# A change to a kernel

A Trainium2 kernel in raw Bass. Each change is traced through the code before it is run; then its result is given, and at the end why.

## The inputs

From the reference program:

~~~python
D_MODEL = 1024
BATCH = 1
SEQ = 512
DEPTH = 1
MEM_LEN = 256
EPS = 1e-6
NSA_HEADS = 8
NSA_KV_GROUPS = 2
NSA_HEAD_DIM = 128
CMP_BLOCK = 32
CMP_STRIDE = 16
CMP_HIDDEN = 256
SEL_BLOCK = 64
N_SELECT = 16
WINDOW = 512
Q_BLOCK = 128
ROPE_THETA = 500000.0
ROT_DIM = NSA_HEAD_DIM // 4
RET_HEADS = 4
RET_QK_DIM = 64
RET_V_DIM = 128
RET_CHUNK = 128
RET_THETA = 10000.0
MEM_HEADS = 4
MEM_HEAD_DIM = 128
NSA_WIDTH = NSA_HEADS * NSA_HEAD_DIM
RET_WIDTH = RET_HEADS * RET_V_DIM
MEM_WIDTH = MEM_HEADS * MEM_HEAD_DIM
MIX_WIDTH = NSA_WIDTH + RET_WIDTH + MEM_WIDTH
NSA_KV_WIDTH = NSA_KV_GROUPS * NSA_HEAD_DIM
IN_SPLITS = (NSA_WIDTH, 3 * 2 * NSA_KV_WIDTH, 3 * NSA_HEADS, RET_HEADS * RET_QK_DIM,
             RET_HEADS * RET_QK_DIM, RET_WIDTH, MEM_WIDTH, MIX_WIDTH)
IN_WIDTH = 6168
kernel_name = "hymba_nsa_retention_memory_layer"
_drawn_inputs = setup_inputs
def setup_inputs(seed: int = 0) -> dict:
    key = jax.random.key(seed)
    ks = jax.random.split(key, 20)
    f32 = jnp.float32
    def w(k, shape, fan_in):
        return jax.random.normal(k, shape, f32) * (fan_in ** -0.5)
    def gain(k, shape):
        return 1.0 + 0.05 * jax.random.normal(k, shape, f32)
    x = jax.random.normal(ks[0], (BATCH, SEQ, D_MODEL), f32)
    mem = jax.random.normal(ks[1], (BATCH, MEM_LEN, D_MODEL), f32)
    offsets = jax.random.randint(ks[2], (BATCH, 1), 0, 1024, dtype=jnp.int32)
    positions = (offsets + jnp.arange(SEQ, dtype=jnp.int32)[None, :]).astype(jnp.int32)
    L = DEPTH
    return {
        "x": x,
        "mem": mem,
        "positions": positions,
        "norm_pre": gain(ks[3], (L, D_MODEL)),
        "w_in": w(ks[4], (L, D_MODEL, IN_WIDTH), D_MODEL),
        "cmp_pos_k": 0.1 * jax.random.normal(ks[5], (L, CMP_BLOCK, NSA_HEAD_DIM), f32),
        "cmp_w1_k": w(ks[6], (L, CMP_BLOCK * NSA_HEAD_DIM, CMP_HIDDEN), CMP_BLOCK * NSA_HEAD_DIM),
        "cmp_w2_k": w(ks[7], (L, CMP_HIDDEN, NSA_HEAD_DIM), CMP_HIDDEN),
        "cmp_pos_v": 0.1 * jax.random.normal(ks[8], (L, CMP_BLOCK, NSA_HEAD_DIM), f32),
        "cmp_w1_v": w(ks[9], (L, CMP_BLOCK * NSA_HEAD_DIM, CMP_HIDDEN), CMP_BLOCK * NSA_HEAD_DIM),
        "cmp_w2_v": w(ks[10], (L, CMP_HIDDEN, NSA_HEAD_DIM), CMP_HIDDEN),
        "ret_gn": gain(ks[11], (L, RET_WIDTH)),
        "mem_norm": gain(ks[12], (L, D_MODEL)),
        "w_mem_kv": w(ks[13], (L, D_MODEL, 2 * MEM_WIDTH), D_MODEL),
        "w_out": w(ks[14], (L, MIX_WIDTH, D_MODEL), MIX_WIDTH),
        "norm_post": gain(ks[15], (L, D_MODEL)),
    }
def setup_inputs(seed=0):
    import zlib
    import numpy as np
    out = dict(_drawn_inputs(seed))
    spreads = {}
    factors = {'cmp_pos_k': 64.0,
     'mem_norm': 8.0,
     'cmp_w1_k': 6.692,
     'cmp_w2_k': 6.772,
     'cmp_pos_v': 8.0,
     'cmp_w1_v': 2.682,
     'ret_gn': 8.0}
    for name, (base, spread) in spreads.items():
        noise = np.random.default_rng([zlib.crc32(name.encode()), seed]).standard_normal(out[name].shape)
        drawn = base * np.exp(spread * noise) if base else spread * noise
        out[name] = __import__('jax').numpy.asarray(drawn.astype(out[name].dtype))
    for name, factor in factors.items():
        out[name] = (out[name] * factor).astype(out[name].dtype)
    return out
~~~

## The kernel

This version passes the check below. Parts that the changes do not touch are left out, as marked.

~~~python
import math
from contextlib import ExitStack
import numpy as np
import concourse.bass as bass
from concourse import mybir
F32 = mybir.dt.float32
F32R = mybir.dt.float32r
I32 = mybir.dt.int32
ACT = mybir.ActivationFunctionType
ALU = mybir.AluOpType
AX = mybir.AxisListType
P = 128
D = 1024
T = 512
MEM = 256
EPS = 1e-6
DH = 128
GROUPS, PER_GROUP = 2, 4
HEADS = GROUPS * PER_GROUP
RET_HEADS, RET_QK, RET_V = 4, 64, 128
MEM_HEADS = 4
# ... lines 22 to 25 left out
NSA_THETA, RET_THETA = 500000.0, 10000.0
SCALE = DH ** -0.5
NEG = -2.0 ** 100
KT = D // P
TT = T // P
MT = MEM // P
MIX_TILES = HEADS + RET_HEADS + MEM_HEADS
NSA0, RET0, MEM0 = 0, HEADS, HEADS + RET_HEADS
VP = 4
VC = 256
# ... lines 36 to 42 stand in the diff
BLK_N = GROUPS * N_CMP
BLK_W = CMP_BLOCK * BLK_N + (P - BLK_N)
OUT_ORDER = [*range(RET0, MIX_TILES), *range(NSA0, RET0)]
C_Q, C_KV, C_G = 0, HEADS * DH, HEADS * DH + 6 * GROUPS * DH
C_RQ = C_G + 3 * HEADS
C_RK = C_RQ + RET_HEADS * RET_QK
C_RV = C_RK + RET_HEADS * RET_QK
C_MQ = C_RV + RET_HEADS * RET_V
# ... lines 51 to 53 left out
S_GPRE, S_GMEM, S_GN = 0, KT, 2 * KT
S_FREQ = S_GN + RET_HEADS
S_POS = S_FREQ + 4
S_W2 = S_POS + 2 * CMP_BLOCK
S_COLS = S_W2 + 2 * 2 * DH
# ... lines 59 to 83 stand in the diff
    for p in range(GROUPS * TT * 2):
        s += [("pair", "att", p)]
        if p in fill:
            s += [("late", *fill[p])]
    s += [("pair", "flush", 0)]
    s += [("slab", "gate", NSA0 + h) for h in range(PER_GROUP, HEADS)]
    s += [("slab", "out", n) for n in range(MIX_TILES)]
    return s
SCHEDULE = schedule()
SLABS = [(kind, n) for what, kind, n in SCHEDULE if what in ("slab", "late")]
LATE = {after: slab[1:] for slab, after in zip(SCHEDULE, SCHEDULE[1:]) if slab[0] == "late"}
PAIRS = GROUPS * TT * 2
def pair_of(p):
    return p // (2 * TT), p // 2 % TT, 2 * (p % 2)
def parts_of_step(kind, n, hh):
    if kind == "flush":
        return [(PAIRS - 2, 1), (PAIRS - 1, 0), (PAIRS - 1, 1)][hh]
    p, part = (n - 2, 1) if hh == 0 else (n - 1, 0)
    return (p, part) if p >= 0 else None
def blocks_of_part(p, part):
    i = pair_of(p)[1]
    cut = (i + 1) // 2
# ... lines 106 to 109 left out
    for what, kind, n in SCHEDULE:
# ... lines 111 to 127 left out
PJ_KINDS = ("memk", "memq", "retq", "retk", "kc", "vc", "ks", "kw", "q", "gate")
def slab_words(kind):
    return SLAB if kind == "v" else D
def build(nc, x, mem, positions, small, gpost, w_proj, w_val, w_mem, w_cmp, w_out, out):
    ctx = ExitStack()
    with ctx:
        at = [16512]
        def sb(name, shape, dt=F32, offset=None):
            size = 4 * int(np.prod(shape[1:]))
            if offset is None:
                offset = at[0]
                at[0] += (size + 31) // 32 * 32
            return nc.alloc_sbuf_tensor_at(name, shape, dt, offset=offset)
# ... lines 141 to 149 stand in the diff
        keys_hi, keys_lo = (sb(f"keys_{p}", [P, GROUPS, KEYS], F32R) for p in ("hi", "lo"))
        v_hi, v_lo = (sb(f"v_{p}", [P, TT, 2 * VC], F32R) for p in ("hi", "lo"))
# ... lines 152 to 156 left out
        gates = sb("gates", [P, TT, 3 * HEADS])
        gate_t = sb("gate_t", [P, TT, GC])
        nsa_rot = sb("nsa_rot", [P, 2, T])
        sumsq = sb("sumsq", [P, 16])
# ... lines 161 to 171 left out
        q_at = region
# ... lines 173 to 182 left out
        x_nat = sb("x_nat", [P, TT, D], F32, mixed_at)
        mem_nat = sb("mem_nat", [P, MT, D], F32, mixed_at + TT * D * 4)
        square = sb("square", [P, D], F32, mixed_at + (TT + MT) * D * 4)
# ... lines 186 to 194 left out
        mk_hi = sb("mk_hi", [P, MEM_HEADS, MEM], F32R, keys_at)
        mk_lo = sb("mk_lo", [P, MEM_HEADS, MEM], F32R, keys_at + 4096)
        mv_hi = sb("mv_hi", [P, MT, T], F32R, keys_at + 8192)
        mv_lo = sb("mv_lo", [P, MT, T], F32R, keys_at + 12288)
        mprob = [sb(f"mprob{i}", [P, 2, MEM], F32, p_at + i * 2048) for i in range(2)]
        decay = sb("decay", [P, RET_HEADS, T], F32, mixed_at)
        decay_i = sb("decay_i", [P, T], I32, mixed_at + 16384)
        ret_v = sb("ret_v", [P, TT, RET_HEADS * RET_V], F32, mixed_at + 8192)
        ret_q = sb("ret_q", [P, RET_HEADS, T], F32, q_at)
        ret_k = sb("ret_k", [P, 2, T], F32, q_at + 8192)
        ret_rot = sb("ret_rot", [P, 2, T], F32, p_at + 12288)
        ret_z = sb("ret_z", [P, T], F32, q_at + 12288)
        inner = [sb(f"inner{i}", [P, 1280], F32, q_at + 16384 + i * 5120) for i in range(2)]
        ret_n = [sb(f"ret_n{i}", [P, TT, RET_V], F32, q_at + 26624 + i * 2048) for i in range(2)]
        masks_f = sb("masks_f", [P, TT * CMP_COLS + 2 * P], F32, p_at + 4096)
        z_cmp = sb("z_cmp", [P, 4, T], F32, p_at + 4096)
        blk = sb("blk", [P, BLK_W], F32, q_at)
        blk_hi = sb("blk_hi", [P, BLK_W], F32R, q_at + 8224)
# ... lines 213 to 220 stand in the diff
        y_sq = sb("y_sq", [P, D], F32, z_at)
        ps = ctx.enter_context(nc.psum_tensor("ps", [P, 8, 512], F32))
        S_, O_, PJ_, T_ = 0, 3, 4, 6
        ld_mem, ld_x, ld_par, ld_pos = sem("ld_mem"), sem("ld_x"), sem("ld_par"), sem("ld_pos")
        ld_res, ld_post = sem("ld_res"), sem("ld_post")
        slab_loaded = [sem(f"slab_loaded{i}") for i in range(RING)]
        slab_hi_ready, slab_lo_ready, slab_used = sem("slab_hi_ready"), sem("slab_lo_ready"), sem("slab_used")
        pool_step, act_step, dve_step = sem("pool_step"), sem("act_step"), sem("dve_step")
        consts_ready = sem("consts_ready")
        squares_done = sem("squares_done")
# ... lines 231 to 233 left out
        turned_mem, turned_x = sem("turned_mem"), sem("turned_x")
        mem_hi, x_hi, mem_lo, x_lo = sem("mem_hi"), sem("x_hi"), sem("mem_lo"), sem("x_lo")
# ... lines 236 to 248 left out
        z_done = sem("z_done")
# ... lines 250 to 253 left out
        mix_hi_ready, mix_ready = sem("mix_hi_ready"), sem("mix_ready")
        y_full, y_squared, y_meansq, y_rstd, y_ready, y_stored = (
            sem("y_full"), sem("y_squared"), sem("y_meansq"), sem("y_rstd"), sem("y_ready"),
# ... lines 257 to 265 stand in the diff
            e.wait_ge(t_drained[0], (uses + 1) // 2)
            if uses >= 2:
# ... lines 268 to 271 left out
        def gated_by(t):
            return [s for s in SLABS if s[0] == "gate"].index(("gate", t)) + 1
        def wait_head_out(e, t):
            if t >= MEM0:
                step = ("mem", "flush", 0) if t == MIX_TILES - 1 else ("mem", "att", 2 * (t - MEM0) + 2)
                e.wait_ge(o_drained, O_USED[step])
            elif t >= RET0:
                k = T_USED["ret", "turn", t - RET0] - 1
                e.wait_ge(t_drained[k % 2], k // 2 + 1)
            else:
                p = (t // PER_GROUP * TT + TT - 1) * 2 + t % PER_GROUP // 2
                e.wait_ge(o_drained, O_USED[("pair", "att", p + 2) if p + 2 < PAIRS else ("pair", "flush", 0)])
        RET_PROJ = [("retq", 0), ("retq", 1), ("retk", 0), ("retk", 1)]
        Z_ORDER = [s for s in SLABS if s[0] in ("retq", "retk", "ks", "kw", "q", "gate")]
# ... lines 286 to 288 left out
        Z_INDEX = {s: i for i, s in enumerate(Z_ORDER)}
# ... lines 290 to 306 left out
        def _(sp):
            sp.dma_start(mem_nat[:, :, :], mem.rearrange("(t p) d -> p t d", p=P)).then_inc(ld_mem, 16)
            sp.dma_start(par[:, :], small).then_inc(ld_par, 16)
            src = {}
            for i, s in enumerate([s for s in SLABS if s[0] in ("memq", "retq", "retk", "kc", "vc", "ks", "kw", "q", "gate")]):
                src[s] = w_proj[i]
            for v in range(2 * VP):
                src["v", v] = w_val[v]
            for h in range(MEM_HEADS):
                src["memk", h] = w_mem[h]
                src["memv", h] = w_mem[MEM_HEADS + h]
            for n in range(8):
                src["w1k", n] = w_cmp[n]
                src["w1v", n] = w_cmp[8 + n]
            for n in range(MIX_TILES):
                src["out", n] = w_out[n]
            for n, s in enumerate(SLABS):
                if s == ("out", 0):
                    sp.wait_ge(s_full, 2 * MEM_HEADS + 2 * PAIRS)
# ... lines 326 to 332 stand in the diff
                    sp.dma_start(x_nat[:, :, :], x.rearrange("(t p) d -> p t d", p=P)).then_inc(ld_x, 16)
            for t in range(TT):
                sp.wait_ge(y_ready, t + 1)
                sp.dma_start(out[t * P:(t + 1) * P, :], y_sb[t % 2][:, :]).then_inc(y_stored[t], 16)
            for t in range(TT):
                sp.wait_ge(y_stored[t], 16)
        @block.gpsimd
        def _(pool):
# ... lines 341 to 346 left out
            pool.affine_select(out=ident[:, :], in_=ident[:, :], compare_op=ALU.not_equal, fill=1.0, base=0,
# ... lines 348 to 367 left out
            pool.wait_ge(turned_x, KT)
# ... lines 369 to 371 left out
            pool.wait_ge(decay_exp, RET_HEADS)
# ... lines 373 to 375 left out
            for what, kind, n in SCHEDULE:
# ... lines 377 to 390 left out
                elif (what, kind) == ("ret", "values"):
# ... lines 392 to 395 left out
        def _(act):
# ... lines 397 to 403 left out
            def split():
                n = n_split[0]
                if n == len(SLABS):
# ... lines 407 to 414 stand in the diff
            t_marks = []
# ... lines 416 to 420 left out
            def turned_block(w):
# ... lines 422 to 425 left out
                act.activation(pt_hi[k % 2][:, 0:w], ps[:, T_ + k % 2, 0:w], ACT.Copy).then_inc(t_hi, 1)
            def head_out(dst, src):
                o_uses[0] += 1
                act.wait_ge(pv_done, pvs[0])
                act.activation(dst, src, ACT.Copy).then_inc(o_drained, 1)
# ... lines 431 to 442 left out
            def mem_out(u):
                h, half = u // 2, u % 2
                head_out(mixed[:, MEM0 + h, half * 2 * P:(half + 1) * 2 * P], ps[:, O_, 0:2 * P])
            def head_exps(p, hh):
# ... lines 447 to 459 left out
                act.activation(o[:, 0:CMP_COLS], flat[:, 224:256], ACT.Exp, bias=nbias[:, u % 2, 0:1], scale=SCALE,
                               accum_out=ssum[:, u % 2, 0:1])
# ... lines 462 to 475 left out
            def finish_rot():
# ... lines 477 to 484 left out
                act.activation(dst, src if kind == "q" else blocks_of(src), ACT.Copy).then_inc(rot_hi, 1)
            def take_z():
                k = z_uses[0]
                z_uses[0] += 1
                if k >= 2:
                    act.wait_ge(z_done, k - 1)
                return z[k % 2]
            def project(kind, n):
                if kind in ("memk", "memq"):
# ... lines 494 to 497 left out
                    act.activation(dst, src, ACT.Copy).then_inc(pj_hi, 1)
                elif kind == "memv" and n == 3:
                    wait_slab_used(act, "memv", 3)
                    act.activation(mv_hi[:, :, :], ps[:, S_:S_ + 2, :], ACT.Copy).then_inc(memv_hi, 1)
                elif kind == "v" and n % 2:
# ... lines 503 to 506 left out
                    if piece < 2:
                        act.activation(v_hi[:, :, piece * VC:(piece + 1) * VC], src[:, :, 0:VC], ACT.Copy).then_inc(val_copied, 1)
                    else:
                        act.activation(ret_v[:, :, (piece - 2) * VC:(piece - 1) * VC], src[:, :, 0:VC], ACT.Copy).then_inc(val_copied, 1)
# ... lines 511 to 513 left out
                elif kind in ("retq", "retk"):
                    wait_slab_used(act, kind, n)
                    t = take_z()
                    for b in range(4):
                        act.activation(t[32 * b:32 * b + 32, :], ps[32 * (b ^ 1):32 * (b ^ 1) + 32, pj_bank(kind, n), :],
                                       ACT.Copy).then_inc(ret_swapped, 1)
                elif kind in ("kc", "vc", "ks", "kw", "q"):
                    wait_slab_used(act, kind, n)
                    if kind in ("kc", "vc"):
                        dst = z_cmp[:, (2 if kind == "vc" else 0) + n, :]
                    else:
                        dst = take_z()[:, :]
                    j = PJ_ORDER.index((kind, n))
                    act.activation(dst, ps[:, PJ_ + j % 2, :], ACT.Copy).then_inc(pj_drained[j % 2], 1)
                    finish_rot()
                    if kind != "vc":
                        pending.append((kind, n))
                elif kind == "gate":
                    finish_rot()
# ... lines 533 to 548 stand in the diff
                    hi = m_hi if kind == "mem" else h_hi
                    if kind == "mem":
                        act.wait_ge(ld_mem, 16)
                        act.activation(square[:, :], mem_nat[:, 0, :], ACT.Square,
                                       accum_out=sumsq[:, 0:1]).then_inc(squares_done, 1)
                        for _ in range(LEAD):
                            split()
# ... lines 556 to 569 stand in the diff
                            act.activation(decay[:, h, :], decay_i[:, :], ACT.Exp,
                                           scale=math.log1p(-(2.0 ** (-5 - h)))).then_inc(decay_exp, 1)
                elif what == "tables":
                    act.wait_ge(consts_ready, 2 + TT + 1)
                    act.activation(ident_r[:, :], ident[:, :], ACT.Copy).then_inc(rounded_ready, 1)
                    act.activation(masks[:, :], masks_f[:, :], ACT.Copy).then_inc(rounded_ready, 1)
# ... lines 576 to 582 left out
                elif what == "slab":
# ... lines 584 to 586 left out
                    elif n + LEAD < MIX_TILES:
                        mixed_hi(n + LEAD)
# ... lines 589 to 601 stand in the diff
                    finish_rot()
                elif (what, kind) == ("ret", "scores"):
                    t_uses[0] += TT
                elif (what, kind) == ("ret", "values"):
                    o_uses[0] += 1
                elif (what, kind) == ("ret", "turn"):
                    k = take_t()
                    act.activation(mixed[:, RET0 + n, :], ps[:, T_ + k % 2, :], ACT.Copy,
                                   scale=par[:, S_GN + n:S_GN + n + 1]).then_inc(t_drained[k % 2], 1)
                elif what == "blocks":
# ... lines 612 to 615 left out
                    act.activation(blk_hi[:, :], blk[:, :], ACT.Copy).then_inc(blk_hi_ready, 1)
                elif what == "hidden":
# ... lines 618 to 622 left out
                    act.activation(hid[0:BLK_N, 0, :], ps[0:BLK_N, O_, 0:CMP_HIDDEN], ACT.Copy).then_inc(o_drained, 1)
                    act.wait_ge(o_drained, o_uses[0])
                    act.activation(hid[0:BLK_N, 1, :], hid[0:BLK_N, 0, :], ACT.Square).then_inc(hid_sq, 1)
# ... lines 626 to 628 left out
                elif what == "mlp":
                    k = take_t()
                    act.activation(hid_t[:, :, :], ps[:, T_ + k % 2, 0:2 * P].rearrange("p (c r) -> p c r", c=2)[:, :, 0:BLK_N],
                                   ACT.Copy, scale=0.5).then_inc(t_drained[k % 2], 1)
                    k = take_t()
                    if kind == "k":
                        act.activation(keys_hi[:, :, 0:N_CMP], ps[:, T_ + k % 2, 0:BLK_N].rearrange("p (g n) -> p g n", g=2),
                                       ACT.Copy).then_inc(t_hi, 1)
                    else:
                        act.activation(vc_hi[0:N_CMP, :, :], ps[0:N_CMP, T_ + k % 2, 0:2 * P].rearrange("p (g n) -> p g n", g=2),
                                       ACT.Copy).then_inc(t_hi, 1)
                elif what == "pair" and kind == "att":
                    for hh in range(2):
                        pp = parts_of_step(kind, n, hh)
# ... lines 643 to 649 stand in the diff
                elif what == "pair":
                    for hh in range(3):
# ... lines 652 to 657 left out
            for t in range(TT):
# ... lines 659 to 661 left out
                act.activation(y_sq[:, :], ps[:, 2 * t:2 * t + 2, :].rearrange("p h c -> p (h c)"), ACT.Square,
                               accum_out=sumsq[:, 10 + t:11 + t]).then_inc(y_squared, 1)
        @block.vector
        def _(dve):
# ... lines 666 to 671 left out
            def split():
                n = n_split[0]
                if n == len(SLABS):
# ... lines 675 to 677 left out
                w = slab_words(SLABS[n][0])
                dve.tensor_tensor(slab_lo[n % RING][:, 0:w], slab_raw[n % RING][:, 0:w],
                                  slab_hi[n % RING][:, 0:w].bitcast(F32), ALU.subtract).then_inc(slab_lo_ready, 1)
# ... lines 681 to 686 left out
                return k
            def turned_block(w):
# ... lines 689 to 696 stand in the diff
                for r in range(nr):
                    dve.tensor_scalar(nat[:, r, :], nat[:, r, :], rstd[:, r0 + r:r0 + r + 1], None,
                                      ALU.mult).then_inc(normed, 1)
# ... lines 700 to 711 left out
            def head_front(p, hh):
                g, i, h0 = pair_of(p)
# ... lines 714 to 738 left out
            def finish_rot():
# ... lines 740 to 747 left out
                dve.tensor_tensor(lo, src if kind == "q" else blocks_of(src), hi.bitcast(F32),
                                  ALU.subtract).then_inc(z_done, 1)
            def project(kind, n):
                if kind in ("memk", "memq"):
                    j = PJ_ORDER.index((kind, n))
                    dve.wait_ge(pj_hi, SPLIT_ORDER.index((kind, n)) + 1)
# ... lines 754 to 771 left out
                elif kind in ("retq", "retk"):
# ... lines 773 to 778 left out
                    else:
                        dve.wait_ge(z_done, z_uses[0])
# ... lines 781 to 785 left out
                    if kind == "retk":
                        dve.tensor_tensor(ret_k[:, n, :], ret_z[:, :], t[:, :], ALU.add).then_inc(z_done, 1)
                    else:
# ... lines 789 to 791 left out
                        ins.then_inc(z_done, 1)
                elif kind in ("kc", "vc", "ks", "kw", "q"):
                    if kind != "vc":
# ... lines 795 to 798 left out
                        if kind == "kc":
# ... lines 800 to 805 left out
                    if kind != "vc":
                        pending.append((kind, n))
                elif kind == "gate":
# ... lines 809 to 811 left out
                    j = PJ_ORDER.index((kind, n))
                    dve.wait_ge(gate_tanh, gated_by(n))
                    dve.scalar_tensor_tensor(t[:, :], t[:, :], 1.0, ps[:, PJ_ + j % 2, :], ALU.add, ALU.mult).then_inc(pj_drained[j % 2], 1)
# ... lines 815 to 828 stand in the diff
                    gain = S_GMEM if kind == "mem" else S_GPRE
                    hi, lo = (m_hi, m_lo) if kind == "mem" else (h_hi, h_lo)
                    if kind == "mem":
# ... lines 832 to 838 stand in the diff
                        dve.wait_ge(mem_hi if kind == "mem" else x_hi, k + 1)
                        dve.scalar_tensor_tensor(lo[:, k, :], turn_bank(kind, k), par[:, gain + k:gain + k + 1],
                                                 hi[:, k, :].bitcast(F32), ALU.mult,
                                                 ALU.subtract).then_inc(mem_lo if kind == "mem" else x_lo, 1)
# ... lines 843 to 853 stand in the diff
                    link(dve.tensor_scalar(ang[:, :], posf[:, :], par[:, S_FREQ:S_FREQ + 1], None, ALU.mult))
                    magic = 12582912.0
# ... lines 856 to 865 left out
                elif what == "slab":
# ... lines 867 to 871 left out
                elif what == "mem" and kind == "att":
# ... lines 873 to 883 stand in the diff
                    if n == 0:
                        dve.wait_ge(decay_ready, 1 + RET_HEADS)
# ... lines 886 to 896 left out
                elif (what, kind) == ("ret", "values"):
# ... lines 898 to 906 left out
                    if n >= 2:
                        dve.wait_ge(t_full, T_USED["ret", "turn", n - 2])
# ... lines 909 to 914 left out
                elif what == "blocks":
                    i = 0 if kind == "k" else 1
                    if i == 0:
                        dve.wait_ge(rot_turned, 2)
                        for g in range(GROUPS):
                            wait_pj_drained(dve, "vc", g)
                        dve.wait_ge(ret_full, RET_HEADS)
# ... lines 922 to 944 left out
                elif what == "mlp":
# ... lines 946 to 955 left out
                elif what == "pair" and kind == "att":
                    for hh in range(2):
# ... lines 958 to 961 left out
                        head_front(n, hh)
# ... lines 963 to 969 stand in the diff
                        for j in blocks_of_part(*parts_of_step(kind, n, hh)):
# ... lines 971 to 975 left out
            for t in range(TT):
                y = ps[:, 2 * t:2 * t + 2, :].rearrange("p h c -> p (h c)")
                dve.wait_ge(y_squared, t + 1)
                dve.tensor_scalar(meansq[:, 10 + t:11 + t], sumsq[:, 10 + t:11 + t], 1.0 / D, EPS, ALU.mult,
# ... lines 980 to 986 left out
        def _(pe):
# ... lines 988 to 994 left out
            def product(dst, w, m, first=True, last=True):
                pe.matmul(dst, w[0], m[0], start=first, stop=False)
                pe.matmul(dst, w[0], m[1], start=False, stop=False)
                return pe.matmul(dst, w[1], m[0], start=False, stop=last)
# ... lines 999 to 1010 left out
            def mem_scores(u):
                h, half = u // 2, u % 2
# ... lines 1013 to 1096 left out
            def fill(chunks):
                if not running:
                    if SLABS[slabs[0]][0] not in PJ_KINDS:
                        return
                    running.append(project(*SLABS[slabs[0]]))
# ... lines 1102 to 1104 left out
            def finish_slab():
                for _ in (running.pop() if running else project(*SLABS[slabs[0]])):
                    pass
                slabs[0] += 1
            def project(kind, n):
                s = slabs[0]
                pe.wait_ge(slab_lo_ready, s + 1)
                hi, lo = slab_hi[s % RING], slab_lo[s % RING]
                if kind in PJ_KINDS:
                    j = PJ_ORDER.index((kind, n))
                    if j >= 2:
                        pe.wait_ge(pj_drained[j % 2], j // 2)
                    if j in (4, 5):
                        pe.wait_ge(val_drained, VP)
# ... lines 1119 to 1129 stand in the diff
                            r = slice(t * P, (t + 1) * P)
                            k = 2 * n + kk
                            ins = product(ps[:, S_ + t, :], (m_hi[:, k, r], m_lo[:, k, r]), (hi[:, c], lo[:, c]),
                                          k == 0, k == KT - 1)
                elif kind == "v":
                    piece, half = n // 2, n % 2
                    if half == 0:
# ... lines 1137 to 1140 left out
                    elif piece == 0:
                        pe.wait_ge(x_lo, KT)
                    bank = 4 * (piece % 2)
                    for t in range(TT):
                        r = slice(t * P, (t + 1) * P)
                        for kk in range(4):
                            k = 4 * half + kk
                            c = slice(kk * VW, (kk + 1) * VW)
                            ins = product(ps[:, bank + t, 0:VW], (h_hi[:, k, r], h_lo[:, k, r]), (hi[:, c], lo[:, c]),
                                          k == 0, k == KT - 1)
                elif kind in ("w1k", "w1v"):
# ... lines 1152 to 1154 left out
                    for cc in range(W1_C):
# ... lines 1156 to 1158 left out
                        ins = product(ps[:, O_, 0:CMP_HIDDEN], (blk_hi[:, b], blk_lo[:, b]), (hi[:, m], lo[:, m]),
                                      c == 0, c == CMP_BLOCK - 1)
                ins.then_inc(slab_used, 1)
            def out_products(n, t, s):
                hi, lo = slab_hi[s % RING], slab_lo[s % RING]
# ... lines 1164 to 1170 stand in the diff
                if what == "norm":
                    if kind == "mem":
                        pe.wait_ge(consts_ready, 1)
                    pe.wait_ge(normed, MT if kind == "mem" else MT + TT)
                    nat, rows = (mem_nat, MT) if kind == "mem" else (x_nat, TT)
                    for k in range(KT):
                        if kind == "x" and k == 0:
                            pe.wait_ge(memv_drained, 1)
                        if kind == "x" and k == 4:
                            wait_pj_all_drained(pe, MEM_HEADS)
# ... lines 1181 to 1192 stand in the diff
                    if n == 0:
                        pe.wait_ge(val_drained, VP)
# ... lines 1195 to 1199 left out
                    fill(2)
                    if n:
                        mem_values(n - 1, k)
                    fill(2)
                elif what == "mem":
                    k = mem_turn(2 * MEM_HEADS - 1)
                    fill(4)
                    mem_values(2 * MEM_HEADS - 1, k)
                elif (what, kind) == ("ret", "scores"):
                    if n == 0:
                        pe.wait_ge(z_done, len(RET_PROJ))
# ... lines 1211 to 1215 left out
                elif (what, kind) == ("ret", "values"):
                    o_bank()
                    wait_t_drained(pe, T_USED["ret", "scores", n])
# ... lines 1219 to 1225 left out
                elif (what, kind) == ("ret", "turn"):
                    pe.wait_ge(o_drained, O_USED["ret", "values", n])
# ... lines 1228 to 1247 left out
                elif what == "pair" and kind == "att":
                    if n == 0:
                        wait_t_drained(pe, t_uses[0])
                        pe.wait_ge(consts_ready, 2 + TT + 1 + 2)
                        pe.wait_ge(rounded_ready, 2)
                        pe.wait_ge(z_done, Z_INDEX["q", PER_GROUP - 1] + 1)
                    if n == 2 * TT:
                        pe.wait_ge(z_done, Z_INDEX["q", HEADS - 1] + 1)
                    for hh in range(2):
                        pair_half(parts_of_step(kind, n, hh), (n, hh))
                elif what == "pair":
                    for hh in range(3):
                        pair_half(parts_of_step(kind, n, hh), None)
# ... lines 1261 to 1264 left out
            for n in range(by_slab):
                pe.wait_ge(slab_lo_ready, s0 + n + 1)
# ... lines 1267 to 1273 left out
                ins.then_inc(slab_used, 1)
            pe.wait_ge(slab_lo_ready, s0 + MIX_TILES)
# ... lines 1276 to 1280 left out
def frequencies():
    f = np.zeros((P, 4), np.float32)
    row = np.arange(32)
    ret = RET_THETA ** (-(row % (RET_QK // 2)) / (RET_QK // 2))
# ... lines 1285 to 1291 left out
def kernel(x, mem, positions, norm_pre, w_in, cmp_pos_k, cmp_w1_k, cmp_w2_k, cmp_pos_v, cmp_w1_v, cmp_w2_v,
# ... lines 1293 to 1306 left out
    half = MEM_HEADS * DH
# ... lines 1308 to 1327 left out
~~~

## The check

Each version is built for the chip and then run in the instruction-level simulator with its race detector on. The run must end, and the outputs must be finite and agree with the reference within bounds. A version can fail by a data race, a semaphore race, a deadlock, NaN or inf, wrong values, a read of memory that it has not written, or a refusal by the build. The simulator fills memory that was never written with NaN and refuses most reads of bytes that still belong to an earlier tile. The race detector takes semaphore waits and drains, with what follows from them, as order. Queue order serves between TensorE's matmuls and transposes, except in the row-tile case below; on another engine it does not order a compute instruction's write after an earlier compute instruction's read, whatever the distance. It also counts as data races, when nothing orders them, two engines on one PSUM bank and 32-partition quadrant, reads included; two matmuls from different row tiles of one tiling mode into one bank and quadrant; and two Pool instructions in which different Q7 cores both read or both write the same 16 partitions, the cores being counted from each operand's start partition. A wait on an engine's compute instruction covers its earlier compute instructions. Most reads of SBUF or PSUM bytes last written under another tensor's name are refused, padding included.

## Change 1, to the kernel above

~~~diff
--- before.py
+++ after.py
@@ -36,7 +36,8 @@
 GC = 3 * HEADS // VP
 VW = VC + GC
 SLAB = 4 * VW
-RING = 3
+RING = 4
+MIX_RING = 3
 LEAD = 2
 KEYS = CMP_COLS + 2 * T
 W1_C = 4
@@ -59,25 +60,29 @@
 def schedule():
     s = [("norm", "mem", 0)]
     s += [("slab", "memk", h) for h in range(MEM_HEADS)]
-    s += [("tables", "rot", 0)]
     s += [("slab", "memv", v) for v in range(4)]
     s += [("norm", "x", 0)]
-    s += [("slab", "v", v) for v in range(2 * VP)]
+    s += [("slab", "v", 0), ("angles", "rot", 0), ("slab", "v", 1), ("tables", "rot", 0)]
+    s += [("slab", "v", v) for v in range(2, 2 * VP)]
     s += [("slab", "memq", h) for h in range(MEM_HEADS)]
     for u, (kind, n) in enumerate([("retq", 0), ("retq", 1), ("retk", 0), ("retk", 1)]):
         s += [("mem", "att", 2 * u), ("mem", "att", 2 * u + 1), ("late", kind, n)]
-    s += [("mem", "flush", 0)]
-    for h, (kind, n) in enumerate([("kc", 0), ("kc", 1), ("vc", 0), ("vc", 1)]):
-        s += [("ret", "scores", h), ("ret", "values", h), ("slab", kind, n)]
+    s += [("mem", "flush", 0), ("slab", "kc", 0)]
+    for h, (kind, n) in enumerate([("kc", 1), ("vc", 0), ("vc", 1), ("ks", 0)]):
+        s += [("ret", "scores", h)]
         if h:
-            s += [("ret", "turn", h - 1)]
-    s += [("blocks", "k", 0), ("slab", "ks", 0), ("ret", "turn", RET_HEADS - 1), ("slab", "ks", 1)]
+            s += [("ret", "values", h - 1)]
+        if h > 1:
+            s += [("ret", "turn", h - 2)]
+        s += [("slab", kind, n)]
+    s += [("ret", "values", RET_HEADS - 1), ("ret", "turn", RET_HEADS - 2)]
+    s += [("blocks", "k", 0), ("slab", "ks", 1), ("ret", "turn", RET_HEADS - 1)]
     for n, fill in enumerate([("kw", 0), ("kw", 1), ("gate", MEM0), None]):
         s += [("slab", "w1k", 2 * n), ("slab", "w1k", 2 * n + 1)] + ([("slab", *fill)] if fill else [])
-    s += [("blocks", "v", 0), ("hidden", "k", 0), ("slab", "gate", MEM0 + 1), ("mlp", "k", 0)]
-    for n, fill in enumerate([("gate", MEM0 + 2), ("gate", MEM0 + 3), ("q", 0), ("q", 1)]):
-        s += [("slab", "w1v", 2 * n), ("slab", "w1v", 2 * n + 1), ("slab", *fill)]
-    s += [("hidden", "v", 0), ("slab", "q", 2), ("mlp", "v", 0), ("slab", "q", 3), ("slab", "gate", RET0)]
+    s += [("hidden", "k", 0), ("slab", "gate", MEM0 + 1), ("blocks", "v", 0), ("slab", "gate", MEM0 + 2), ("mlp", "k", 0)]
+    for n, fill in enumerate([("gate", MEM0 + 3), ("gate", RET0), ("q", 0), None]):
+        s += [("slab", "w1v", 2 * n), ("slab", "w1v", 2 * n + 1)] + ([("slab", *fill)] if fill else [])
+    s += [("hidden", "v", 0), ("slab", "q", 1), ("mlp", "v", 0), ("slab", "q", 2), ("slab", "q", 3)]
     fill = {p: ("q", PER_GROUP + p) for p in range(4)}
     fill |= {4 + n: ("gate", RET0 + 1 + n) for n in range(3)}
     fill |= {p: ("gate", NSA0 + n) for n, p in enumerate((9, 10, 12, 14))}
@@ -141,9 +146,11 @@
         def sem(name):
             return ctx.enter_context(nc.semaphore(name))
         h_hi, h_lo = (sb(f"h_{p}", [P, KT, T], F32R) for p in ("hi", "lo"))
+        slab_hi = [sb(f"slab_hi{i}", [P, SLAB], F32R) for i in range(RING)]
+        slab_raw_at = at[0]
         slab_raw = [sb(f"slab_raw{i}", [P, SLAB]) for i in range(RING)]
-        slab_hi = [sb(f"slab_hi{i}", [P, SLAB], F32R) for i in range(RING)]
-        slab_lo = [sb(f"slab_lo{i}", [P, SLAB], F32R) for i in range(RING)]
+        slab_size = (slab_raw_at - at[0]) // -RING
+        slab_lo = [sb(f"slab_lo{i}", [P, SLAB], F32R, slab_raw_at + i * slab_size) for i in range(RING)]
         mixed_at = at[0]
         mixed = sb("mixed", [P, MIX_TILES, T])
         keys_at = at[0]
@@ -213,8 +220,8 @@
         blk_lo = sb("blk_lo", [P, BLK_W], F32R, q_at + 16448)
         hid = sb("hid", [P, 4, CMP_HIDDEN], F32, p_at + 12288)
         hid_t = sb("hid_t", [P, 2, BLK_N], F32, q_at + 30720)
-        mix_hi = [sb(f"mix_hi{i}", [P, T], F32R, q_at + i * 2048) for i in range(RING)]
-        mix_lo = [sb(f"mix_lo{i}", [P, T], F32R, q_at + (RING + i) * 2048) for i in range(RING)]
+        mix_hi = [sb(f"mix_hi{i}", [P, T], F32R, q_at + i * 2048) for i in range(MIX_RING)]
+        mix_lo = [sb(f"mix_lo{i}", [P, T], F32R, q_at + (MIX_RING + i) * 2048) for i in range(MIX_RING)]
         gpost_b = sb("gpost_b", [P, D], F32, q_at + 12288)
         x_res = sb("x_res", [P, TT, D], F32, q_at + 16384)
         y_sb = [sb(f"y_sb{i}", [P, D], F32, pt_at + i * D * 4) for i in range(2)]
@@ -257,9 +264,7 @@
             [sem(f"y_stored{t}") for t in range(TT)])
         block = ctx.enter_context(nc.Block())
         def turn_bank(kind, k):
-            if kind == "mem":
-                return ps[:, 4 + k // 2, k % 2 * MEM:(k % 2 + 1) * MEM]
-            return ps[:, k, :]
+            return ps[:, (4 + k) % KT, 0:MEM] if kind == "mem" else ps[:, k, :]
         def wait_slab_used(e, kind, n):
             e.wait_ge(slab_used, SLABS.index((kind, n)) + 1)
         def wait_t_drained(e, uses):
@@ -326,7 +331,7 @@
                     sp.dma_start(x_res[:, :, :], x.rearrange("(t p) d -> p t d", p=P)).then_inc(ld_res, 16)
                     sp.dma_start(gpost_b[:, :], gpost.partition_broadcast(P)).then_inc(ld_post, 16)
                 if n >= RING:
-                    sp.wait_ge(slab_lo_ready, n - RING + 1)
+                    sp.wait_ge(slab_used, n - RING + 1)
                 w = slab_words(s[0])
                 sp.dma_start(slab_raw[n % RING][:, 0:w], src[s]).then_inc(slab_loaded[n % RING], 16)
                 if n == RING - 1:
@@ -407,8 +412,6 @@
                     return
                 n_split[0] += 1
                 act.wait_ge(slab_loaded[n % RING], 16 * (n // RING + 1))
-                if n >= RING:
-                    act.wait_ge(slab_used, n - RING + 1)
                 w = slab_words(SLABS[n][0])
                 act.activation(slab_hi[n % RING][:, 0:w], slab_raw[n % RING][:, 0:w], ACT.Copy).then_inc(slab_hi_ready, 1)
             t_uses, s_uses, o_uses, z_uses, pvs = [0], [0], [0], [0], [0]
@@ -533,16 +536,18 @@
                     wait_slab_used(act, kind, n)
                     t = take_z()
                     act.activation(t[:, :], ps[:, pj_bank(kind, n), :], ACT.Tanh, scale=0.5).then_inc(gate_tanh, 1)
-            def late_slab(*step):
+            def late_split(*step):
                 if step in LATE:
                     split()
+            def late_project(*step):
+                if step in LATE:
                     project(*LATE[step])
             def mixed_hi(n):
-                if n >= RING:
-                    act.wait_ge(slab_used, SLABS.index(("out", 0)) + n - RING + 1)
+                if n >= MIX_RING:
+                    act.wait_ge(slab_used, SLABS.index(("out", 0)) + n - MIX_RING + 1)
                 t = OUT_ORDER[n]
                 act.wait_ge(z_done, Z_INDEX["gate", t] + 1)
-                act.activation(mix_hi[n % RING][:, :], mixed[:, t, :], ACT.Copy).then_inc(mix_hi_ready, 1)
+                act.activation(mix_hi[n % MIX_RING][:, :], mixed[:, t, :], ACT.Copy).then_inc(mix_hi_ready, 1)
             for what, kind, n in SCHEDULE:
                 if what == "norm":
                     gain = S_GMEM if kind == "mem" else S_GPRE
@@ -556,14 +561,15 @@
                         act.wait_ge(ld_par, 16)
                     for k in range(KT):
                         src = turn_bank(kind, k)
-                        if kind == "mem":
-                            act.wait_ge(turned_mem, k // 2 + 1)
-                            if k % 2:
-                                act.wait_ge(mem_lo, k)
-                        else:
-                            act.wait_ge(turned_x, k + 1)
+                        act.wait_ge(turned_mem if kind == "mem" else turned_x, k + 1)
                         act.activation(hi[:, k, :], src, ACT.Copy,
                                        scale=par[:, gain + k:gain + k + 1]).then_inc(mem_hi if kind == "mem" else x_hi, 1)
+                    if kind == "mem":
+                        act.wait_ge(ld_x, 16)
+                        for r in range(TT // 2):
+                            act.wait_ge(squares_done, 1 + r)
+                            act.activation(square[:, :], x_nat[:, r, :], ACT.Square,
+                                           accum_out=sumsq[:, 2 + r:3 + r]).then_inc(squares_done, 1)
                     if kind == "x":
                         act.wait_ge(decay_iota, 1)
                         for h in range(RET_HEADS):
@@ -589,13 +595,15 @@
                 elif what == "mem" and kind == "att":
                     if n:
                         mem_turned(n - 1)
-                    late_slab(what, kind, n)
+                    late_split(what, kind, n)
                     mem_exps(n)
+                    late_project(what, kind, n)
                     if n:
                         mem_out(n - 1)
                 elif what == "mem":
                     mem_turned(2 * MEM_HEADS - 1)
-                    late_slab(what, kind, n)
+                    late_split(what, kind, n)
+                    late_project(what, kind, n)
                     mem_out(2 * MEM_HEADS - 1)
                     t_marks.clear()
                 elif what == "rot":
@@ -643,7 +651,8 @@
                         if pp:
                             pair_turned(*pp)
                         if hh == 0:
-                            late_slab(what, kind, n)
+                            late_split(what, kind, n)
+                            late_project(what, kind, n)
                         head_exps(n, hh)
                         if pp and pp[1]:
                             pair_out(pp[0])
@@ -689,8 +698,8 @@
                 k = take_t_hi()
                 dve.tensor_tensor(pt_lo[k % 2][:, 0:w], ps[:, T_ + k % 2, 0:w], pt_hi[k % 2][:, 0:w].bitcast(F32),
                                   ALU.subtract).then_inc(t_drained[k % 2], 1)
-            def norm_rows(nat, r0, nr, part):
-                dve.wait_ge(squares_done, 1)
+            def norm_rows(nat, r0, nr, part, squares):
+                dve.wait_ge(squares_done, squares)
                 dve.tensor_scalar(meansq[:, r0:r0 + nr], sumsq[:, r0:r0 + nr], 1.0 / D, EPS, ALU.mult,
                                   ALU.add).then_inc(meansq_ready, 1)
                 dve.wait_ge(rstd_ready, part)
@@ -815,14 +824,16 @@
                     dve.wait_ge(pj_drained[j % 2], j // 2 + 1)
                     wait_head_out(dve, n)
                     dve.scalar_tensor_tensor(mixed[:, n, :], t[:, :], 0.5, mixed[:, n, :], ALU.mult, ALU.mult).then_inc(z_done, 1)
-            def late_slab(*step):
+            def late_split(*step):
                 if step in LATE:
                     split()
+            def late_project(*step):
+                if step in LATE:
                     project(*LATE[step])
             def mixed_lo(n):
                 t = OUT_ORDER[n]
                 dve.wait_ge(mix_hi_ready, n + 1)
-                dve.tensor_tensor(mix_lo[n % RING][:, :], mixed[:, t, :], mix_hi[n % RING][:, :].bitcast(F32),
+                dve.tensor_tensor(mix_lo[n % MIX_RING][:, :], mixed[:, t, :], mix_hi[n % MIX_RING][:, :].bitcast(F32),
                                   ALU.subtract).then_inc(mix_ready, 1)
             for what, kind, n in SCHEDULE:
                 if what == "norm":
@@ -832,7 +843,7 @@
                         dve.wait_ge(ld_mem, 16)
                         link(dve.scalar_tensor_tensor(square_v[:, :], mem_nat[:, 1, :], 1.0, mem_nat[:, 1, :], ALU.mult,
                                                       ALU.mult, accum_out=sumsq[:, 1:2]))
-                        norm_rows(mem_nat, 0, MT, 1)
+                        norm_rows(mem_nat, 0, MT, 1, 1)
                         split()
                         dve.wait_ge(ld_par, 16)
                     for k in range(KT):
@@ -843,11 +854,11 @@
                     if kind == "mem":
                         split()
                         dve.wait_ge(ld_x, 16)
-                        for r in range(TT):
+                        for r in range(TT // 2, TT):
                             link(dve.scalar_tensor_tensor(square_v[:, :], x_nat[:, r, :], 1.0, x_nat[:, r, :], ALU.mult,
                                                           ALU.mult, accum_out=sumsq[:, 2 + r:3 + r]))
-                        norm_rows(x_nat, 2, TT, 2)
-                elif what == "tables":
+                        norm_rows(x_nat, 2, TT, 2, 1 + TT // 2)
+                elif what == "angles":
                     dve.wait_ge(ld_pos, 16)
                     link(dve.tensor_copy(posf[:, :], posi[:, :]))
                     dve.wait_ge(ld_par, 16)
@@ -873,11 +884,13 @@
                     if n:
                         turned_block(T)
                     mem_front(n)
-                    late_slab(what, kind, n)
+                    late_split(what, kind, n)
                     mem_back(n)
+                    late_project(what, kind, n)
                 elif what == "mem":
                     turned_block(T)
-                    late_slab(what, kind, n)
+                    late_split(what, kind, n)
+                    late_project(what, kind, n)
                 elif what == "rot":
                     finish_rot()
                 elif (what, kind) == ("ret", "scores"):
@@ -963,7 +976,8 @@
                         for w in widths[2:]:
                             turned_block(w)
                         if hh == 0:
-                            late_slab(what, kind, n)
+                            late_split(what, kind, n)
+                            late_project(what, kind, n)
                         head_back(n, hh)
                 elif what == "pair":
                     for hh in range(3):
@@ -1119,11 +1133,15 @@
                     mh, ml, w = (m_hi, m_lo, MEM) if kind == "memk" else (h_hi, h_lo, T)
                     for k in range(KT):
                         c = slice(k * P, (k + 1) * P)
+                        if kind == "memk" and n < 2:
+                            pe.wait_ge(mem_lo, max(k, n) + 1)
                         ins = product(ps[:, PJ_ + j % 2, 0:w], (hi[:, c], lo[:, c]), (mh[:, k, :], ml[:, k, :]),
                                       k == 0, k == KT - 1)
                         if k < KT - 1:
                             yield True
                 elif kind == "memv":
+                    if n == 0:
+                        pe.wait_ge(mem_lo, KT)
                     for kk in range(2):
                         c = slice(kk * T, (kk + 1) * T)
                         for t in range(MT):
@@ -1164,7 +1182,7 @@
                 r = slice(t * P, (t + 1) * P)
                 for half in range(2):
                     c = slice(half * T, (half + 1) * T)
-                    ins = product(ps[:, 2 * t + half, :], (mix_hi[n % RING][:, r], mix_lo[n % RING][:, r]),
+                    ins = product(ps[:, 2 * t + half, :], (mix_hi[n % MIX_RING][:, r], mix_lo[n % MIX_RING][:, r]),
                                   (hi[:, c], lo[:, c]), n == 0, n == MIX_TILES - 1)
                 return ins
             for what, kind, n in SCHEDULE:
@@ -1181,12 +1199,7 @@
                         dst = turn_bank(kind, k)
                         for r in range(rows):
                             ins = pe.transpose(dst[:, r * P:(r + 1) * P], nat[:, r, k * P:(k + 1) * P], ident[:, :])
-                        if kind == "x":
-                            ins.then_inc(turned_x, 1)
-                        elif k % 2:
-                            ins.then_inc(turned_mem, 1)
-                    if kind == "mem":
-                        pe.wait_ge(mem_lo, KT)
+                        ins.then_inc(turned_x if kind == "x" else turned_mem, 1)
                 elif what in ("slab", "late") and kind != "out":
                     finish_slab()
                 elif what == "mem" and kind == "att":
~~~

### Trace

1. Hunks in order.
- Constants: RING 3→4, new MIX_RING = 3.
- Schedule: `angles` split from `tables`; `kc 0` before `ret scores 0`; ret values/turn staggered; `blocks v` after `hidden k`; gates and q moved.
- SBUF: slab_lo placed on slab_raw. mix_hi/mix_lo indexed by MIX_RING.
- PSUM: `turn_bank` for mem is one bank per k.
- SP waits slab_used instead of slab_lo_ready; ACT split loses its slab_used wait.
- `late_slab` split in two on ACT and DVE.
- ACT norm: per-k turned_mem waits, squares of x rows 0 and 1; DVE squares rows 2 and 3, and `norm_rows` takes a squares count.
- PE: mem_lo waits move into memk and memv; turned_mem rises per k.

2. Addresses. `slab_size = (slab_raw_at - at[0]) // -RING`: four raw slabs of SLAB = 4*262 = 1048 words are 4192 bytes each, so -16768 // -4 = 4192, and lo[i] sits exactly on raw[i]. Slab storage falls from nine slabs to eight, so space shrinks. mix_lo[2] ends at q_at+12288, where gpost_b starts.

3. Is raw destroyed before ACT reads it? ACT reads raw and increments slab_hi_ready; the DVE split subtracts after it (its wait is in lines 675-677, untouched). DVE reads raw[0:w] and writes lo[0:w] at the same addresses, element on element, so no shifted overlap arises. The name rule holds too: DMA writes w words as raw, ACT and DVE read w as raw, DVE writes w as lo, PE reads as lo.

4. Is a slot reused too soon? Slab 4 goes to slot 0 after `slab_used >= 1`, PE's last matmul on slab 0; the Trainium skill's TensorE page has matmuls complete in program order. Slab n waits n-3, meaning slab n-4 is used. ACT writes slab_hi only after `slab_loaded[n % 4] >= 16*(n//4+1)`, and that DMA was issued after slab_used, so the removed ACT wait is carried by this chain. One DMA per slot is in flight, so no count mixes.

5. Does the stricter SP wait starve a split? At slab step n the engines split n+2, which needs slab n-2 used. PE reaches n-2 with splits already done. The first four loads need no wait, and x_nat is issued after slab 3 without one, so ACT and DVE waits on ld_x can be met.

6. PSUM for mem. k = 0..7 gives banks 4,5,6,7,0,1,2,3, columns 0:256. ACT reads after turned_mem k+1, DVE after mem_hi k+1, so they never share a bank. memk 0 writes bank 4 after mem_lo >= 1; memk 1 writes bank 5 after max(0,1)+1 = 2. At k=7 both wait 8. Operands m_hi[k], m_lo[k] are covered by mem_lo k+1. memk 2 and 3 follow, and memv in banks 0 and 1 waits mem_lo 8. The x transposes reuse banks 0, 1 after memv_drained, and 4, 5 after the PJ drain; banks 2, 3, 6, 7 are free by mem_lo 8.

7. Squares. squares_done is 1 after mem row 0. ACT r=0 waits 1 and makes 2; r=1 waits 2 and makes 3. DVE waits 1+2 = 3 before scaling x_nat in place. Columns 2,3 are ACT's and 4,5 DVE's. The scratch `square` is rewritten only after the previous increment. square_v's address is left out; both scratches were already written side by side for mem.

8. Angles. DVE computes them between v 0 and v 1; ACT's `tables` comes after v 1. Even a DVE wait on ACT there could be met, since v 1 was split at least one step earlier. Tables still precede memq and every rotation. The angle buffers' addresses are left out.

9. Late order. At att 2, ACT now runs exps(2), then retq 0. PE finished retq 0 before att 2, and fill starts retq 1, j=9, needing j=7 drained. At att 4 fill takes j=10, needing retq 0 (j=8), drained at att 2. At flush fill takes kc 0, j=12, needing j=10, drained in att 6 after mem_back(6), which needs only scores already issued. No cycle.

10. Retention. Order: scores0; scores1, values0; scores2, values1, turn0; scores3, values2, turn1; values3, turn2; later turn3. inner[h%2] is rewritten by scores h, and values h-2 is issued one step before. `T_USED["ret","turn",n-2]` for values 2 is turn0 and for values 3 turn1, both earlier. ACT's t and o counts follow SCHEDULE. The wait inside DVE scores is in lines left out. blocks k waits ret_full 4, and values3 precedes it; rot_turned 2 is met by kc 1's rotation, whose slab precedes blocks k.

11. Compression. blocks v follows hidden k, so PE has finished w1k before blk_hi is rewritten; mlp k uses hid and hid_t at q_at+30720, beyond blk_lo's end near 24672. q 0 before the last w1v slabs was already the pattern. gate RET0 needs turn 0, long issued. z ring: ks 0 is use 4, waiting z_done 3, met by the four ret projections.

12. Output tail. mixed_hi(15) waits for out slab 12 used, so PE must release 13 by slab: `by_slab` must be at least 13. Its definition is left out. The old version needed 13 as well, for the same expression with 3. Were it tied to RING it would fall by one and could starve; no printed line shows that. Loading out 15 needs only out 11 used, which is looser than before.

13. Weighing. No printed line gives a race or a cycle. The riskiest new access is the DMA into slab_raw over slab_lo, closed by `sp.wait_ge(slab_used, n - RING + 1)`. The leftover risk is a stall in the tail or an unseen alias in the moved tables. The forecast is that it passes.

Verdict before the run: it passes the check (chance of passing: 72 in 100).

### Result

The version deadlocked.

~~~text
DeadlockException: Deadlock detected!
simulate(): machine quiescent with 29 timeline(s) still parked — deadlock:
  core 0 I-1964: parked on SemWait { wait: SyncWait { sync_type: semaphore, id: 145, ant_name: Some("s_full"), wait_mode: sem_ge_imm, wait_value: Some(9), wait_reg: None }, receive_overhead_ns: 7 }
  core 0 I-270: parked on SemWait { wait: SyncWait { sync_type: semaphore, id: 112, ant_name: Some("slab_used"), wait_mode: sem_ge_imm, wait_value: Some(58), wait_reg: None }, receive_overhead_ns: 0 }
  core 0 I-4536: parked on SemWait { wait: SyncWait { sync_type: semaphore, id: 158, ant_name: Some("z_done"), wait_mode: sem_ge_imm, wait_value: Some(17), wait_reg: None }, receive_overhead_ns: 12 }
[cut]
~~~

## Trying a fix

The message, cut after three waits, names no engines. `Z_INDEX["q", PER_GROUP - 1] + 1` recounts to 17: four ret, two ks, two kw, five gates, four q. So z_done 17 is PE's wait at pair att 0. s_full 9 is likely DVE awaiting that step's first scores, after eight memory ones. slab_used 58 fits SP loading slab 61 while q 4, slab 57, is unissued. `project` puts q 3 in `pending`; only a later `finish_rot` completes it. Moving gate RET0 ahead of q 3 removed that flush: the next projection, late q 4, follows pair att 0. With PE's wait as it stands, the repair must complete q 3 before att 0. The existing `rot` branches do it and keep the new slab order; q 7 already has gates after it.

~~~diff
--- before.py
+++ after.py
@@ -83,5 +83,5 @@
     for n, fill in enumerate([("gate", MEM0 + 3), ("gate", RET0), ("q", 0), None]):
         s += [("slab", "w1v", 2 * n), ("slab", "w1v", 2 * n + 1)] + ([("slab", *fill)] if fill else [])
-    s += [("hidden", "v", 0), ("slab", "q", 1), ("mlp", "v", 0), ("slab", "q", 2), ("slab", "q", 3)]
+    s += [("hidden", "v", 0), ("slab", "q", 1), ("mlp", "v", 0), ("slab", "q", 2), ("slab", "q", 3), ("rot", "q", 3)]
     fill = {p: ("q", PER_GROUP + p) for p in range(4)}
     fill |= {4 + n: ("gate", RET0 + 1 + n) for n in range(3)}
~~~

ACT and DVE both run `finish_rot()` at the new step, before either enters pair att 0, so z_done reaches 17 and PE can issue the scores. The step adds no slab, and the next `finish_rot` should find nothing pending, as between consecutive gates. Left-out schedule loops likely ignore a `rot` step. The main remaining risk is a second fault in attention or the output tail, where `by_slab` is unseen; passing remains likelier. Chance of passing: 83 in 100.

The patched version passed the check.

The pass confirms that completing q 3 before pair att 0 ends the deadlock, and that the left-out schedule loops accept the step, which the forecast only called likely. It cures the fault: the new step calls `finish_rot()` for the pending q 3 before pair att 0 instead of after it, and the new slab order stays. A gate put back between q 3 and att 0 is another place for that flush. The patched version was not run on a chip.

## Why change 1 failed

The rule comes from the code: on ACT, `project` for a q slab copies the bank out, runs `finish_rot()` for what was already pending, and only then runs `pending.append((kind, n))`, so each rotation rests on a later step's flush. Before the change, `("slab", "q", 3), ("slab", "gate", RET0)` supplied that flush.

A chip would hang too; the debugging-hangs page of the Trainium skill names unsatisfiable semaphore waits as a cause.

The trace in hindsight. Step 11 fell short: "gate RET0 needs turn 0, long issued" is true but incomplete. It checked what the moved gate needs, not what it did for its predecessor. Step 10 had asked what meets the wait of blocks k on kc 1's rotation, yet the like was not asked of q 3.

Step 11 tested the z ring only at ks 0. Step 1 noted that gates and q moved, yet no step visited PE's `z_done` wait on entering the pairs. The printed `pending.append`, the gate branch's `finish_rot()`, the schedule, the definition of `LATE` and that wait were enough, given that ACT and DVE need the scores of pair att 0 before they go on. Their own waits for those scores stand in lines left out; the `s_full` 9 in the message fits one of them.

Step 13's "No printed line gives a race or a cycle" is therefore false. Its leftover risks, the tail and the moved tables, are not what the message shows. The tail concern of step 12 is no fault in the patched version, which passed with that code left alone.

Step 12's "looser than before" is false for the load of out 15: it used to wait only until out 12 was split (`slab_lo_ready`), which needed out 9 used, and now waits for out 11 used. Only the split of out 15, which used to wait for out 12 used, became looser. This played no part in the deadlock.

To carry over. When slabs are reordered in a schedule where a projection's last step is deferred to the next projection, find which step now flushes each pending one, and check that no wait on its count comes before that flush on the engines that must perform it, or on an engine whose results they need first.
